# A change to a kernel

A Trainium2 kernel in raw Bass for eight cores. Each change is traced through the code before it is run; then its result is given, and at the end why.

## The inputs

From the reference program:

~~~python
D_MODEL = 2048
BATCH = 8
SEQ = 2048
DEPTH = 1
HEAD_DIM = 128
N_HEADS_TOTAL = D_MODEL // HEAD_DIM
N_FOX_HEADS = N_HEADS_TOTAL // 2
N_SWA_HEADS = N_HEADS_TOTAL - N_FOX_HEADS
N_SWA_KV_HEADS = max(1, N_SWA_HEADS // 4)
SWA_WINDOW = 128
Q_BLOCK = 128
D_FF = 4 * D_MODEL
ROPE_THETA = 10000.0
NORM_EPS = 1e-6
FOX_W = N_FOX_HEADS * HEAD_DIM
SWA_Q_W = N_SWA_HEADS * HEAD_DIM
SWA_KV_W = N_SWA_KV_HEADS * HEAD_DIM
MIX_W = FOX_W + SWA_Q_W
IN_SPLITS = [FOX_W, FOX_W, FOX_W, N_FOX_HEADS, SWA_Q_W, SWA_KV_W, SWA_KV_W]
IN_PROJ_W = sum(IN_SPLITS)
N_MOD = 6
kernel_name = "hymba_fox_swa_sink_hybrid"
def setup_inputs(seed: int = 0) -> dict:
    key = jax.random.key(seed)
    ks = jax.random.split(key, 16)
    f32 = jnp.float32
    D = D_MODEL
    def nrm(k, shape, s):
        return jax.random.normal(k, shape, f32) * s
    return {
        "x": nrm(ks[0], (BATCH, SEQ, D), 1.0),
        "c": nrm(ks[1], (BATCH, D), 1.0),
        "w_mod": nrm(ks[2], (DEPTH, D, N_MOD * D), D ** -0.5),
        "b_mod": nrm(ks[3], (DEPTH, N_MOD * D), 0.02),
        "g_pre_mix": 1.0 + nrm(ks[4], (DEPTH, D), 0.02),
        "g_post_mix": 1.0 + nrm(ks[5], (DEPTH, D), 0.02),
        "w_in": nrm(ks[6], (DEPTH, D, IN_PROJ_W), D ** -0.5),
        "b_forget": jax.random.uniform(ks[7], (DEPTH, N_FOX_HEADS), f32, 1.0, 5.0),
        "swa_sinks": nrm(ks[8], (DEPTH, N_SWA_HEADS), 0.5),
        "w_out": nrm(ks[9], (DEPTH, MIX_W, D), MIX_W ** -0.5),
        "g_pre_mlp": 1.0 + nrm(ks[10], (DEPTH, D), 0.02),
        "g_post_mlp": 1.0 + nrm(ks[11], (DEPTH, D), 0.02),
        "w_up": nrm(ks[12], (DEPTH, D, D_FF), D ** -0.5),
        "w_down": nrm(ks[13], (DEPTH, D_FF, D), D_FF ** -0.5),
    }
~~~

## The kernel

This version passes the check below. Parts that the changes do not touch are left out, as marked.

~~~python
import numpy as np
import ml_dtypes
import concourse.bass as bass
import concourse.mybir as mybir
from contextlib import ExitStack
from concourse.bass_utils import run_bass_kernel_spmd
F32 = mybir.dt.float32
BF16 = mybir.dt.bfloat16
AF = mybir.ActivationFunctionType
ALU = mybir.AluOpType
D = 2048
S = 2048
KC = 16
NT = 4
TS = 512
EPS = 1e-6
SCALE = 128 ** -0.5
# ... lines 18 to 42 left out
    def up(self, name, *key):
        s = self.sem(name)
        self.n[name] += 1
        self.value[(name,) + key] = self.n[name]
        return s, 1
    def up16(self, name, *key):
        s = self.sem(name)
        self.n[name] += 16
        self.value[(name,) + key] = self.n[name]
        return s, 16
    def at(self, name, *key):
        if self.known is None:
            return self.sem(name), 1
        return self.sem(name), self.known[(name,) + key]
# ... lines 57 to 85 left out
        self.n, self.bank, self.kind, self.w, self.t, self.idx, self.dst = n, n % 2, kind, w, t, idx, dst
        self.bias = None
def plan(orders):
# ... lines 89 to 98 left out
        x.bias = bias_of.get(x.n)
# ... lines 100 to 123 left out
    def bias(kind, w, idx):
# ... lines 125 to 368 left out
    def fox(segs, after=None):
# ... lines 370 to 478 left out
def program(nc, stack, known, T):
# ... lines 480 to 483 left out
    up, up16, at = M.up, M.up16, M.at
    B, bank = T["bufs"], T["banks"]
    mix, mixF, hT = B["mix"], B["mixF"], B["hT"]
# ... lines 487 to 507 left out
    ones, onesF, modT, bmod, gv, Av = B["ones"], B["onesF"], B["modT"], B["bmod"], B["gv"], B["Av"]
    sqb, accs = [B["sq0"], B["sq1"]], [B["acc0"], B["acc1"]]
    WO = [B[f"WO{i}"] for i in range(16)]
    Y = [B["Y0"], B["Y1"]]
    rots = [qrot, accs[0]]
# ... lines 513 to 518 left out
    def col(buf, i):
        return buf[:, i:i + 1]
# ... lines 521 to 527 left out
    before = {h: heads[i - 1] if i else None for i, h in enumerate(heads)}
# ... lines 529 to 538 left out
    GROUP = [[] for _ in range(KC)]
    for m in range(0, KC, 2):
        GROUP[1 + m // 2] += [("p1", m), ("p1", m + 1)]
    GROUP[1].insert(0, ("r1", 0))
    GROUP[10].append(("r2", 0))
    for i in range(5):
# ... lines 545 to 551 stand in the diff
                ins = pe.matmul(out, lhsT=tilesof(k), rhs=moving(k), start=k == 0, stop=k == KC - 1)
            return ins
        def rows(w, k):
            return weights[w[0]][w[1]][:, k * 128:k * 128 + 128]
        def stat(t, q):
# ... lines 557 to 608 left out
        def bank_ready(x):
# ... lines 610 to 613 left out
            elif x.bias:
# ... lines 615 to 645 left out
        def bias(kind, w, idx, n):
# ... lines 647 to 656 left out
            ins.then_inc(*up("bias", n))
        def vcol(p, w, b):
# ... lines 659 to 663 left out
            value_columns(b, w).then_inc(*up("bias", "v", p))
# ... lines 665 to 676 left out
        def qcol(h, b):
            pe.wait_ge(*(at("bias_out", "v", 1) if h == 0 else at("wv0", 3)))
            columns(bank[b][:, 0:1], lambda k: qh[h][:, k * 128:k * 128 + 128], 1, lambda k: col(shb, k)).then_inc(*up("bias", "q", h))
# ... lines 680 to 816 left out
        def total(s, acc, key):
            pe.wait_ge(*key)
            if s >= 3:
                pe.wait_ge(*(at("tmp", (s - 3) // 2, KC - 1) if s % 2 else at("y2", (s - 3) // 2, KC - 1)))
# ... lines 821 to 824 left out
            pe.matmul(sbank(s)[:, :], lhsT=onesF[:, :], rhs=acc[:, :], start=True, stop=True).then_inc(*up("total", s))
# ... lines 826 to 846 left out
    def scalar(act):
        def sq(t, q):
            i = 4 * t + q
            act.wait_ge(*at(f"x{'AB'[t % 2]}{q}", t))
# ... lines 851 to 853 left out
        def rstd_(t):
            b = bank[STAT_BANK[t]]
            act.wait_ge(*at("stat", 4 * t + 3))
            act.activation(out=b[:, :], in_=b[:, :], func=AF.Ln, bias=EPS, scale=1.0 / D).then_inc(*up("lnx", t))
# ... lines 858 to 860 left out
            act.activation(out=rstd[t % 2][:, :], in_=b[:, :], func=AF.Exp, scale=-0.5).then_inc(*up("rstd", t))
        def wout(t):
            act.wait_ge(*at("wv", t))
            act.activation(out=V["vX"][:, 4 * t:4 * t + 2, :], in_=bank[4][:, :].rearrange("p (a d) -> p a d", a=2),
                           func=AF.Copy).then_inc(*up("wv0", t))
            act.wait_ge(*at("fg", t))
            act.activation(out=lf[:, tok(t)], in_=bank[2][:, :], func=AF.Copy).then_inc(*up("wf", t))
            act.wait_ge(*at("wqk", t))
            act.activation(out=qT[0][:, tok(t)], in_=bank[WAVE_BANKS[t % 2][0]][:, :], func=AF.Copy, scale=SCALE).then_inc(*up("wq", t))
        def evac(x):
            if x.kind == "q":
                act.wait_ge(*at("pj", x.n, 3))
                o = qT[x.idx % 2][:, tok(x.t)]
                if x.idx < 2:
                    act.activation(out=o, in_=bank[x.bank][:, :], func=AF.Copy, scale=SCALE).then_inc(*up("pj_act", x.n))
                else:
                    if x.t == 0:
                        act.wait_ge(*at("bias_out", x.n))
                    act.activation(out=o, in_=bank[x.bank][:, :], func=AF.Identity, bias=col(bq, x.idx),
                                   scale=SCALE).then_inc(*up("pj_act", x.n))
            elif x.kind in ("sq", "sk"):
# ... lines 882 to 887 left out
                act.activation(out=rot[64:128, :], in_=bank[x.bank][0:64, :], func=AF.Copy).then_inc(*up("rot", x.n))
        def bias(kind, w, idx, n):
            if kind == "s":
                act.wait_ge(*at("bias_out", n))
                act.activation(out=bsw[0:64, idx:idx + 1], in_=bs[64:128, idx:idx + 1], func=AF.Copy)
                act.activation(out=bsw[64:128, idx:idx + 1], in_=bs[0:64, idx:idx + 1], func=AF.Copy).then_inc(*up("bsw", idx))
        def fgp(t):
# ... lines 895 to 897 left out
            act.activation(out=lf[0:8, tok(t)], in_=bank[5][0:8, :], func=AF.Exp, bias=bfg[0:8, 1:2], scale=-1.0).then_inc(*up("fge", t))
            act.wait_ge(*at("fge", t))
            act.activation(out=lf[0:8, tok(t)], in_=lf[0:8, tok(t)], func=AF.Ln, bias=1.0).then_inc(*up("lnf", t))
        def rope_tables():
            act.wait_ge(*at("tables", 7))
            act.activation(out=esink[:, :], in_=sinks[:, :], func=AF.Exp).then_inc(*up("esink"))
        def exp(st, b, p, c):
# ... lines 905 to 913 left out
            act.activation(out=P[p][:, c0:TS], in_=bank[b][:, c0:TS], func=AF.Exp,
                           bias=col(Ctok, kb * 8 + h)).then_inc(*up("probs", *st))
        def norm(h, j):
# ... lines 917 to 921 left out
            act.activation(out=rr[:, :], in_=rr[:, :], func=AF.Exp, scale=-1.0).then_inc(*up("inv", h, j))
        def sexp(g, kb, pair):
# ... lines 924 to 931 left out
            act.activation(out=P[(2 * kb + pair) % NPB][:, 0:2 * W], in_=bank[2 + pair][:, 0:2 * W], func=AF.Exp,
                           scale=SCALE).then_inc(*up("sprobs", g, kb, pair))
        def snorm(g, n):
# ... lines 935 to 938 left out
            act.activation(out=rb[:, :], in_=rb[:, :], func=AF.Exp, scale=-1.0).then_inc(*up("sinv", g, n))
        added = []
        def square(src, acc, first, key, done=None):
# ... lines 942 to 945 left out
            if i >= 2:
                act.wait_ge(*at("sq_added", *added[i - 2]))
            added.append(key)
# ... lines 949 to 952 left out
        def woevac(x):
            act.wait_ge(*at("pj_dve", x.n))
            square(Y[0][:, x.idx, :], accs[0], x.idx == 0, (0, 0, x.idx))
# ... lines 956 to 958 left out
        todo = dict(sq=sq, rstd=rstd_, wout=wout, evac=evac, bias=bias, fgp=fgp, rope_tables=rope_tables, exp=exp, norm=norm,
                    sexp=sexp, snorm=snorm, woevac=woevac)
        for what, *a in steps:
            if what in todo:
                todo[what](*a)
        def root(s):
            b = sbank(s)
# ... lines 966 to 972 stand in the diff
                    root(2 * t)
                elif what == "r2":
                    root(2 * t + 1)
                elif what == "p1":
                    act.wait_ge(*at("x1", t, i))
                    if i == 0 and t:
                        act.wait_ge(*at("total", 2 * t - 1))
                    elif i == 0:
# ... lines 981 to 991 stand in the diff
                for mm in ([m - 1] if 0 < m < KC - 1 else [m - 1, m] if m else []):
                    act.wait_ge(*at("out_y", (t - 1) * KC + mm))
                    if mm == 0:
                        act.wait_ge(*at("total", 2 * t - 2))
                    square(Y[t % 2][:, mm, :], accs[0], mm == 0, (t, 0, mm))
        mlp_scalar(act, square)
    def vector(dve):
        def chunk(m):
# ... lines 1000 to 1002 left out
            dve.tensor_tensor(out=col(modT, 16 + m), in0=bank[MOD_BANK][:, 0:1], in1=col(bmod, 16 + m), op=ALU.add).then_inc(*up("mod1", m))
            dve.wait_ge(*at("mod1", m))
            dve.scalar_tensor_tensor(out=Av[:, 0, m:m + 1], in0=col(modT, 16 + m), scalar=1.0, in1=gv[:, 0, m:m + 1],
                                     op0=ALU.add, op1=ALU.mult).then_inc(*up("a0", m))
        def z(t, k):
# ... lines 1008 to 1011 left out
            dve.scalar_tensor_tensor(out=hT[:, t, k, :], in0=xst[t % 2][:, k, :], scalar=Av[:, 0, k:k + 1], in1=rstd[t % 2][:, :],
                                     op0=ALU.mult, op1=ALU.mult).then_inc(*up("z", t, k))
# ... lines 1014 to 1018 left out
        def evac(x):
# ... lines 1020 to 1022 left out
            elif x.kind in ("v", "sv"):
# ... lines 1024 to 1028 left out
                else:
                    if x.idx == 0:
                        dve.wait_ge(*at("bias_out", x.n))
                    dve.tensor_tensor(out=o, in0=src, in1=bsv[:, :].unsqueeze(1).broadcast_to([128, 2, 256]),
                                      op=ALU.add).then_inc(*up("pj_dve", x.n))
        def rope(x):
# ... lines 1035 to 1043 left out
            dve.scalar_tensor_tensor(out=cs[:, :], in0=bank[x.bank][:, :], scalar=col(bs, bi), in1=cosT[:, sl], op0=ALU.add,
                                     op1=ALU.mult).then_inc(*up("pj_dve", x.n))
            dve.scalar_tensor_tensor(out=rot[:, :], in0=rot[:, :], scalar=col(bsw, bi), in1=sinT[:, sl], op0=ALU.add,
                                     op1=ALU.mult).then_inc(*up("rope", "sin", x.n))
# ... lines 1048 to 1050 left out
            dve.tensor_tensor(out=o, in0=cs[:, :], in1=rot[:, :], op=ALU.add).then_inc(*up("rope", i))
        def bias(kind, w, idx, n):
            b = bank[n % 2]
            dve.wait_ge(*at("bias", n))
            if kind == "s":
                ins = dve.tensor_copy(out=col(bs, idx), in_=b[:, 0:1])
            elif kind == "q":
                ins = dve.tensor_scalar(out=col(bq, idx), in0=b[:, 0:1], scalar1=SCALE, scalar2=None, op0=ALU.mult)
# ... lines 1059 to 1063 left out
        def vcol(p, w, b):
            dve.wait_ge(*at("bias", "v", p))
# ... lines 1066 to 1071 left out
        def fgp(t):
# ... lines 1073 to 1075 left out
            dve.tensor_tensor_scan(out=Cf[0:8, tok(t)], data0=rr[0:8, :], data1=lf[0:8, tok(t)],
                                   initial=Cf[0:8, t * TS - 1:t * TS] if t else 0.0, op0=ALU.mult, op1=ALU.add).then_inc(*up("cum", t))
        def qcol(h, b):
            dve.wait_ge(*at("bias", "q", h))
            dve.tensor_scalar(out=col(bq, h), in0=bank[b][:, 0:1], scalar1=SCALE, scalar2=None, op0=ALU.mult).then_inc(*up("bq", h))
            dve.wait_ge(*at("bq", h))
            dve.tensor_copy(out=col(bqb, h), in_=col(bq, h)).then_inc(*up("bq", "b", h))
# ... lines 1083 to 1085 left out
        def qkb(h, b):
# ... lines 1087 to 1089 left out
            dve.tensor_tensor(out=c, in0=c, in1=bank[b][:, 0:16].unsqueeze(2), op=ALU.add).then_inc(*up("ctok", "b", h))
# ... lines 1091 to 1093 left out
        def mod_fin(g):
# ... lines 1095 to 1098 left out
            dve.tensor_tensor(out=o, in0=src, in1=bb, op=ALU.add).then_inc(*up("mod_out", g))
            dve.wait_ge(*at("mod_out", g))
            if g == 0:
                dve.tensor_copy(out=shb[:, :], in_=modT[:, 0:16]).then_inc(*up("shb"))
            elif g == 2:
                dve.tensor_tensor(out=Av[:, 1, :], in0=modT[:, 32:48], in1=gv[:, 1, :], op=ALU.mult)
            elif g == 4:
                dve.scalar_tensor_tensor(out=Av[:, 2, :], in0=modT[:, 64:80], scalar=1.0, in1=gv[:, 2, :], op0=ALU.add,
                                         op1=ALU.mult)
            elif g == 5:
                dve.tensor_tensor(out=Av[:, 3, :], in0=modT[:, 80:96], in1=gv[:, 3, :], op=ALU.mult)
# ... lines 1110 to 1116 left out
        def norm(h, j):
# ... lines 1118 to 1120 left out
            dve.tensor_copy(out=accs[1][:, :], in_=bank[OUT_BANK][:, :]).then_inc(*up("os", h, j))
            dve.wait_ge(*at("os", h, j))
            dve.wait_ge(*at("inv", h, j))
            dve.tensor_tensor(out=mix[:, h, tok(j)], in0=accs[1][:, :], in1=rr[:, :], op=ALU.mult).then_inc(*up("mixw", h, j))
        def quads(b):
            return b[:, :].rearrange("p (a w) -> p a w", a=4)
        def spv(g, n):
# ... lines 1128 to 1135 left out
            dve.tensor_tensor(out=quads((rr, qrot)[n % 2]), in0=quads(bank[DEN_BANK]),
                              in1=esink[:, 4 * g:4 * g + 4].unsqueeze(2).broadcast_to([128, 4, 128]), op=ALU.add).then_inc(*up("sden", g, n))
        def snorm(g, n):
            dve.wait_ge(*at("sinv", g, n))
            dve.tensor_tensor(out=mix[:, 8 + 4 * g:12 + 4 * g, n * 128:n * 128 + 128], in0=quads(bank[5 - n % 2]),
                              in1=quads((rr, qrot)[n % 2]), op=ALU.mult).then_inc(*up("smul", g, n))
        def wob_(m):
            dve.wait_ge(*at("wob", m))
            dve.tensor_copy(out=col(wob, m), in_=bank[MOD_BANK][:, m:m + 1]).then_inc(*up("wobc", m))
        def woevac(x):
            dve.wait_ge(*at("pj", x.n, 1))
            dve.wait_ge(*at("wobc", x.idx))
            dve.tensor_scalar(out=Y[0][:, x.idx, :], in0=bank[x.bank][:, :], scalar1=col(wob, x.idx), scalar2=None,
                              op0=ALU.add).then_inc(*up("pj_dve", x.n))
# ... lines 1150 to 1154 left out
        todo = dict(chunk=chunk, z=z, wout=wout, evac=evac, rope=rope, bias=bias, vcol=vcol, fgb=fgb, fgp=fgp, qcol=qcol, fgt=fgt,
# ... lines 1156 to 1159 left out
        def norm_group(t, m):
            y, x = Y[t % 2], Y[(t + 1) % 2]
            for what, i in GROUP[m]:
                if what == "p1":
                    if i == 0:
                        dve.wait_ge(*at("root", 2 * t))
                    if i % 4 == 0:
                        dve.wait_ge(*at(f"xr{i // 4}", t))
                    if t + i:
                        dve.wait_ge(*at("x1", *((t, i - 1) if i else (t - 1, KC - 1))))
                    dve.wait_ge(*at("sq2", t, 0, i))
                    ins = dve.scalar_tensor_tensor(out=bank[4][:, :], in0=y[:, i, :], scalar=Av[:, 1, i:i + 1], in1=sbank(2 * t)[:, :],
                                                   op0=ALU.mult, op1=ALU.mult)
# ... lines 1173 to 1179 stand in the diff
                        dve.wait_ge(*at(f"x1s{i // 4}", t))
# ... lines 1181 to 1186 stand in the diff
                for mm in ([m - 1] if 0 < m < KC - 1 else [m - 1, m] if m else []):
                    i = (t - 1) * KC + mm
                    dve.wait_ge(*at("out", i))
# ... lines 1190 to 1203 stand in the diff
            if freed:
                pool.wait_ge(*at(*freed))
            if key[0] == "A":
                src = T["wA"][key[1]]
            else:
# ... lines 1209 to 1230 left out
        def add(acc, key, squared=None):
            i = len(added)
            pool.wait_ge(*at(*(squared or ("sq2",) + key)))
            if i:
                pool.wait_ge(*at("sq_added", *added[i - 1]))
            added.append(key)
            pool.tensor_tensor(out=acc[:, :], in0=acc[:, :], in1=sqb[i % 2][:, :], op=ALU.add).then_inc(*up("sq_added", *key))
# ... lines 1238 to 1243 left out
        def woevac(x):
            if x.idx:
                add(accs[0], (0, 0, x.idx))
        pool.dma_start(out=qh[0][:, :], in_=T["wA"][I_Q]).then_inc(*up16("qh0"))
        todo = dict(load=load, rm_start=rm_start, chunk=chunk, qh1=qh1, gate=gate, wo_load=wo_load, x_rest=x_rest, woevac=woevac)
        for what, *a in steps:
            if what in todo:
                todo[what](*a)
        def norm_group(t, m):
# ... lines 1253 to 1258 stand in the diff
                for mm in ([m - 1] if 0 < m < KC - 1 else [m - 1, m] if m else []):
                    if mm:
                        add(accs[0], (t, 0, mm))
        mlp_gpsimd(pool, add)
    def sync(sp):
        def x_tile(t, q):
            sp.dma_start(out=xst[t % 2][:, 4 * q:4 * q + 4, :], in_=T["xP"][t][:, 4 * q:4 * q + 4, :]).then_inc(*up16(f"x{'AB'[t % 2]}{q}", t))
# ... lines 1266 to 1298 left out
        def x_again(t, q):
            sp.dma_start(out=Y[(t + 1) % 2][:, 4 * q:4 * q + 4, :], in_=T["xP"][t][:, 4 * q:4 * q + 4, :]).then_inc(*up16(f"xr{q}", t))
# ... lines 1301 to 1307 left out
        sp.dma_start(out=cc[:, :], in_=T["c_col"]).then_inc(*up16("cc"))
        sp.dma_start(out=bmod[:, :], in_=T["b_modT"]).then_inc(*up16("params", 0))
        sp.dma_start(out=gv[:, :, :], in_=T["gvec"]).then_inc(*up16("params", 1))
# ... lines 1311 to 1317 left out
        def norm_group(t, m):
            for what, i in GROUP[m]:
                if what == "p1" and i % 4 == 3:
                    sp.wait_ge(*at("x1", t, i))
                    sp.dma_start(out=T["x1s"][t][:, i - 3:i + 1, :], in_=Y[t % 2][:, i - 3:i + 1, :]).then_inc(*up16(f"x1s{i // 4}", t))
                if what == "p2" and i % 4 == 3 and t + 1 < NT:
                    sp.wait_ge(*at("h2", t, i))
# ... lines 1325 to 1327 left out
        for t in range(1, NT):
# ... lines 1329 to 1331 left out
    UNITS = [(kind, Tt, g, j) for Tt in range(2) for g in range(4) for kind in "UD" for j in range(8)]
    NU = len(UNITS)
    ORDER = (3, 4, 1, 5, 2, 6, 7)
    OPERAND = {1: "A", 2: "C", 3: "11", 4: "22", 5: "B", 6: "21", 7: "12"}
# ... lines 1336 to 1340 left out
    xslot = sqb + [B[f"xs{i}"] for i in range(6)]
    B12, B21, B22, B11 = range(4)
    LAST_UP = 55
    def sets(n):
        b = 4 * (n % 2)
        return {"Z": bank[b], "Y": bank[b + 1], "X": bank[b + 2], "W": bank[b + 3]}
    def bank_of(n, i):
        return sets(n)[{3: "Z", 5: "Z", 4: "Y", 2: "Y", 1: "X", 7: "X", 6: "W"}[i]]
    def a_in(nm, p):
# ... lines 1350 to 1357 left out
        if nm == "A":
# ... lines 1359 to 1364 left out
    def out_block(u, ij):
        return y_at(2 * u[3] + int(ij[1]) - 1)[:, int(ij[0]) - 1, :]
    def y_at(m):
        return y[:, m if m < 4 else m + 4 if m < 12 else m - 8, :, :]
    def add_x(n):
        return range(3 * n - 3, 3 * n + (n == 5)) if 1 <= n < 6 else ()
# ... lines 1371 to 1400 stand in the diff
        if Tt and what == "A":
            dve.wait_ge(*at("st_in", p, 1))
        if Tt == 0 and what == "C" and p == 0:
            dve.wait_ge(*at("out", 2 * KC + 5))
        if what in "DE":
            dve.wait_ge(*at("in_sum", Tt, "C" if what == "D" else "B", p))
        o, a, b, op = {"A": ("A", "11", "22", ALU.add), "B": ("B", "11", "12", ALU.add), "C": ("C", "21", "22", ALU.add),
                       "D": ("21", "21", "11", ALU.subtract), "E": ("12", "12", "22", ALU.subtract)}[what]
        here = st_in if Tt else a_in
        dve.tensor_tensor(out=here(o, p), in0=here(a, p), in1=here(b, p), op=op).then_inc(*up("in_sum", Tt, what, p))
    def st_in(nm, p):
        if nm == "C":
            return stC[:, :]
        k, o = {"11": (0, 0), "21": (0, 1), "A": (0, 2), "12": (1, 0), "22": (1, 1), "B": (1, 2)}[nm]
# ... lines 1415 to 1417 left out
    def weight_sum(dve, n, i):
        if n >= NU:
            return
        w = raw[n % 2]
        for h in range(2):
            dve.wait_ge(*at(f"raw{n % 2}{h}", n))
        if n:
            dve.wait_ge(*at("prod", n - 1, i))
        a, b, op = {3: (B12, B22, ALU.subtract), 4: (B21, B11, ALU.subtract), 1: (B11, B22, ALU.add), 6: (B11, B12, ALU.add),
                    7: (B21, B22, ALU.add)}[i]
        dve.tensor_tensor(out=ws[i][:, :], in0=w[:, a, :], in1=w[:, b, :], op=op).then_inc(*up("wsum", n, i))
    def load_raw(pool, n, h):
        if n >= NU:
# ... lines 1431 to 1435 left out
    def mlp_tensor(pe):
        def bank_free(n, i):
# ... lines 1438 to 1440 left out
            if n == 1:
                pe.wait_ge(*{3: at("x1", 2, KC - 1), 4: at("y2", 1, KC - 1), 1: at("tmp", 2, KC - 1), 6: at("root", 6)}[i])
# ... lines 1443 to 1448 left out
            elif i == 1:
                pe.wait_ge(*(at("hidden", n - 2, "11") if kind == "U" else at("c11x", n - 2)))
                if n == 65:
                    pe.wait_ge(*at("root", 9))
            else:
                pe.wait_ge(*(at("hidden", n - 2, "22") if kind == "U" else at("c22w", n - 2)))
                if n in (8, 65):
                    pe.wait_ge(*at("root", 7 if n == 8 else 8))
        def product(n, i, pairs, begin=True, end=True):
# ... lines 1458 to 1461 left out
            for p in pairs:
                if n == 64 and i == 3 and p == 0:
                    for q in range(4):
                        pe.wait_ge(*at(f"x1s{q}", "reload"))
                if n == 0:
                    if i in (3, 4):
                        if p == 0 and i == 3:
                            pe.wait_ge(*at("h2", 1, KC - 1))
                    else:
                        pe.wait_ge(*at("in_sum", Tt, {"21": "D", "12": "E"}.get(nm, nm), p))
# ... lines 1472 to 1481 left out
                pe.wait_ge(*at("wsum", n, 7))
                pe.wait_ge(*at("sum134", n))
        def totals(s, acc, where, key):
            pe.wait_ge(*key)
            pe.matmul(where[:, :], lhsT=onesF[:, :], rhs=acc[:, :], start=True, stop=True).then_inc(*up("total", s))
# ... lines 1487 to 1493 stand in the diff
                totals(7, accs[1], w["W"], at("sq_added", 3, 1, KC - 1))
            if n == 64:
                pe.wait_ge(*at("c22w", n - 1))
                totals(8, accs[0], w["W"], at("sq_added", 63, "11"))
                pe.wait_ge(*at("c11x", n - 1))
                totals(9, accs[1], w["X"], at("sq_added", 63, "22"))
        for n, (kind, Tt, g, j) in enumerate(UNITS):
            if kind == "D" and j == 0:
                pe.wait_ge(*at("hid_sum", n - 2, "E"))
# ... lines 1503 to 1506 left out
                for i, key in ((4, ("hidden", n - 1, "22")), (3, ("hidden", n - 1, "11")), (1, ("hid_sum", n - 1, "A")), (6, ("hid_sum", n - 1, "D"))):
                    pe.wait_ge(*at(*key))
                    product(n, i, (7,), begin=False)
                for i, nm in ((5, "B"), (2, "C"), (7, "E")):
# ... lines 1511 to 1514 left out
            for i in ORDER:
                if i in (3, 4, 1, 6):
                    bank_free(n, i)
                    pe.wait_ge(*at("wsum", n, i))
                before(n, i)
# ... lines 1520 to 1527 stand in the diff
            act.wait_ge(*at("relu", n, ij))
            act.activation(out=hid(ij, UNITS[n][3]), in_=mid[:, :], func=AF.Square).then_inc(*up("hidden", n, ij))
        def tail_square(n, ij):
            u = UNITS[n]
            hf = int(ij[0]) - 1
            b = out_block(u, ij)
            act.wait_ge(*at(f"c{ij}", n))
            square(b, accs[hf], u[3] == 0 and ij in ("12", "21"), (n, ij))
            act.wait_ge(*at("sq2", n, ij))
            act.activation(out=b, in_=b, func=AF.Copy, scale=col(Av[:, 3, :], 2 * u[3] + int(ij[1]) - 1)).then_inc(*up("scaled", n, ij))
        def root(s, src, dst):
            act.wait_ge(*at("total", s))
            act.activation(out=src, in_=src, func=AF.Ln, bias=EPS, scale=1.0 / D).then_inc(*up("ln2", s))
            act.wait_ge(*at("ln2", s))
            act.activation(out=dst, in_=src, func=AF.Exp, scale=-0.5).then_inc(*up("root", s))
        def roots(n):
            w = sets(n + 1)
            if n == 0:
                root(6, w["W"][:, :], accs[0][:, :])
            if n == 7:
                root(7, w["W"][:, :], accs[1][:, :])
            if n == 64:
                root(8, w["W"][:, :], accs[0][:, :])
                root(9, w["X"][:, :], accs[1][:, :])
        def extra(n):
# ... lines 1553 to 1559 stand in the diff
                act.activation(out=h2t[:, i, :], in_=Y[1][:, i, :], func=AF.Identity, bias=col(modT, 48 + i),
                               scale=Av[:, 2, i:i + 1]).then_inc(*up("h2", 3, i))
        for n, (kind, Tt, g, j) in enumerate(UNITS):
            b, bp = sets(n), sets(n - 1)
            if n and UNITS[n - 1][0] == "U":
                act.wait_ge(*at("c11", n - 1))
# ... lines 1566 to 1571 left out
            act.activation(out=m3[:, :], in_=b["Z"][:, :], func=AF.Copy).then_inc(*up("m3", n))
            extra(n)
            if kind == "U":
                act.wait_ge(*at("prod", n, 5))
                act.wait_ge(*at("sum34", n))
# ... lines 1577 to 1583 stand in the diff
                relu_square(n, "21", b["Y"], m3)
                act.wait_ge(*at("c22", n))
                relu_square(n, "22", uv, b["W"])
            elif g == 3:
                if j == 0:
                    act.wait_ge(*(at("fin", 31) if Tt else at("st_out", 7, 1)))
# ... lines 1590 to 1606 stand in the diff
            if g:
                dve.wait_ge(*at("c11", n - 16))
                return
            if Tt:
                dve.wait_ge(*at(f"stored{j // 2}", 0, 7))
            elif j == 0:
                dve.wait_ge(*at("x1late", KC - 1))
            elif 2 <= j < 6:
                dve.wait_ge(*at("h2", 3, 4 * (j - 2) + 3))
            elif j == 6:
                dve.wait_ge(*at("h2st3", 3))
        def c11(n):
# ... lines 1619 to 1628 left out
            dve.tensor_tensor(out=o, in0=b["X"][:, :], in1=acc, op=ALU.add).then_inc(*up("c11x", n))
            dve.wait_ge(*at("c11x", n))
            dve.tensor_tensor(out=o, in0=o, in1=b["Z"][:, :], op=ALU.subtract).then_inc(*up("c11", n))
        def c22(n):
# ... lines 1633 to 1643 left out
            dve.tensor_tensor(out=o, in0=b["W"][:, :], in1=acc, op=ALU.add).then_inc(*up("c22w", n))
# ... lines 1645 to 1647 left out
            dve.tensor_tensor(out=o, in0=o, in1=b["Y"][:, :], op=ALU.subtract).then_inc(*up("c22", n))
        def c12(n, ij):
            u, b = UNITS[n], sets(n)["Z" if ij == "12" else "Y"]
            dve.wait_ge(*at("prod", n, 5 if ij == "12" else 2))
            o = out_block(u, ij)
            if u[2]:
                dve.wait_ge(*at(f"c{ij}", n - 16))
                dve.tensor_tensor(out=o, in0=b[:, :], in1=o, op=ALU.add).then_inc(*up(f"c{ij}", n))
            else:
                dve.tensor_copy(out=o, in_=b[:, :]).then_inc(*up(f"c{ij}", n))
        def sum134(n):
# ... lines 1659 to 1664 left out
            dve.tensor_tensor(out=uv[:, :], in0=sets(n)["X"][:, :], in1=sv[:, :], op=ALU.add).then_inc(*up("sum134", n))
        def sum34(n):
# ... lines 1667 to 1675 left out
            dve.tensor_tensor(out=sv[:, :], in0=sets(n)["Y"][:, :], in1=m3[:, :], op=ALU.add).then_inc(*up("sum34", n))
        def hid_sum(n, what):
            j = UNITS[n][3]
            o, a, b, op = {"A": ("A", "11", "22", ALU.add), "B": ("B", "11", "12", ALU.add), "C": ("C", "21", "22", ALU.add),
                           "D": ("21", "21", "11", ALU.subtract), "E": ("12", "12", "22", ALU.subtract)}[what]
            dve.wait_ge(*at("hidden", n, "22" if what == "C" else "11"))
            if what in "DE":
                dve.wait_ge(*at("hid_sum", n, "C" if what == "D" else "B"))
            dve.tensor_tensor(out=hid(o, j), in0=hid(a, j), in1=hid(b, j), op=op).then_inc(*up("hid_sum", n, what))
        def extra(n):
            for i in add_x(n):
                if i == 0:
                    dve.wait_ge(*at("root", 6))
                dve.wait_ge(*at("sq2", 3, 0, i))
                dve.scalar_tensor_tensor(out=Y[1][:, i, :], in0=Y[1][:, i, :], scalar=Av[:, 1, i:i + 1], in1=accs[0][:, :],
                                         op0=ALU.mult, op1=ALU.mult).then_inc(*up("tmp", 3, i))
# ... lines 1692 to 1705 stand in the diff
            first_down = kind == "D" and j == 0
            if n:
                c11(n - 1)
            if first_down:
                hid_sum(n - 1, "C")
                weight_sum(dve, n, 6)
                for what in "ADBE":
                    hid_sum(n - 1, what)
                weight_sum(dve, n, 7)
            elif n:
                weight_sum(dve, n, 7)
                weight_sum(dve, n, 6)
# ... lines 1718 to 1724 left out
            if kind == "D" and g:
                b = out_block(UNITS[n], "11")
                dve.wait_ge(*at("c11", n - 16))
                dve.tensor_tensor(out=b, in0=b, in1=sv[:, :], op=ALU.add).then_inc(*up("y_s", n))
# ... lines 1729 to 1731 left out
                dve.tensor_tensor(out=b, in0=b, in1=uv[:, :], op=ALU.add).then_inc(*up("y_u", n))
            weight_sum(dve, n + 1, 3)
            weight_sum(dve, n + 1, 4)
            if kind == "D":
                if g == 0:
                    y_free(n)
                c12(n, "12")
            weight_sum(dve, n + 1, 1)
            if kind == "D":
                c12(n, "21")
            extra(n)
# ... lines 1743 to 1757 stand in the diff
        def norm(n):
            for i in add_x(n):
                if i % 4 == 0:
                    pool.wait_ge(*at(f"xr{i // 4}", 3))
                pool.wait_ge(*at("tmp", 3, i))
                pool.tensor_tensor(out=Y[1][:, i, :], in0=Y[1][:, i, :], in1=Y[0][:, i, :], op=ALU.add).then_inc(*up("x1late", i))
            for i in norm_in(n):
                if i == 0:
                    pool.wait_ge(*at("root", 7))
                if i % 4 == 0:
                    pool.wait_ge(*at(f"x1s{i // 4}", 3))
                pool.tensor_tensor(out=Y[1][:, i, :], in0=Y[1][:, i, :], in1=accs[1][:, :], op=ALU.mult).then_inc(*up("pool_mul", "h2", i))
        def finish(n):
            for c in finished(n):
                b = y_at(c // 2)[:, c % 2, :]
                if c < 2:
                    pool.wait_ge(*at("root", 8 + c))
                    pool.wait_ge(*at("scaled", 63, "11"))
                pool.tensor_tensor(out=b, in0=b, in1=accs[c % 2][:, :], op=ALU.mult).then_inc(*up("pool_mul", "y", c))
                pool.wait_ge(*at(xs_sem(c), "x1", c))
                pool.wait_ge(*at("pool_mul", "y", c))
                pool.tensor_tensor(out=b, in0=b, in1=xs_of(c)[:, :], op=ALU.add).then_inc(*up("fin", c))
        for n, (kind, Tt, g, j) in enumerate(UNITS):
            if last_group(n - 1) and n:
                add(accs[0], (n - 1, "11"))
            if n + 2 < NU:
                pool.wait_ge(*at("wsum", n, 7 if n == 0 or kind == "D" and j == 0 else 6))
                load_raw(pool, n + 2, 0)
            finish(n)
            for i in add_x(n - 1):
                if i:
                    add(accs[1], (3, 1, i))
            if n + 2 < NU:
                pool.wait_ge(*at("prod", n, 2))
                load_raw(pool, n + 2, 1)
            if last_group(n):
                for ij in ("12", "21", "22"):
                    if j or ij == "22":
                        add(accs[int(ij[0]) - 1], (n, ij))
            norm(n)
# ... lines 1798 to 1807 stand in the diff
            sp.dma_start(out=T["x1s"][3][:, 4 * q:4 * q + 4, :], in_=Y[1][:, 4 * q:4 * q + 4, :]).then_inc(*up16(f"x1s{q}", 3))
        for q in range(4):
            sp.wait_ge(*at("h2", 3, 4 * q + 3))
            sp.dma_start(out=T["h2s"][1][:, 4 * q:4 * q + 4, :], in_=h2t[:, 4 * q:4 * q + 4, :]).then_inc(*up16("h2st3", q))
        sp.wait_ge(*at("h2st2", 3))
        sp.wait_ge(*at("h2st3", 3))
        for p in range(8):
            if p:
                sp.wait_ge(*at("st_out", p - 1, 1))
            for hf in range(2):
                sp.dma_start(out=stA[:, :, hf * TS:hf * TS + TS], in_=T["h2s"][hf][:, 2 * p:2 * p + 2, :]).then_inc(*up16("st_in", p, hf))
            sp.wait_ge(*at("in_sum", 1, "E", p))
# ... lines 1820 to 1823 left out
        for q in range(3):
            k = (0, 6, 11, 16)
            sp.dma_start(out=mix[:, k[q]:k[q + 1], 0:3 * TS], in_=T["a1"][:, k[q]:k[q + 1], :]).then_inc(*up16(f"x1s{q}", "reload"))
        sp.dma_start(out=B["sC"][:, :, :], in_=T["c1"]).then_inc(*up16("x1s3", "reload"))
        def x_load(c):
            if c == 0:
                sp.wait_ge(*at("sq_added", 63, "11"))
            if c == 2:
                sp.wait_ge(*at("prod", 63, 7))
            if c >= 8:
                sp.wait_ge(*at("fin", xs_before(c)))
            sp.dma_start(out=xs_of(c)[:, :], in_=T["x1s"][c % 2][:, c // 2, :]).then_inc(*up16(xs_sem(c), "x1", c))
        for c in range(8):
            x_load(c)
# ... lines 1838 to 1869 stand in the diff
        block.vector(vector)
        block.gpsimd(gpsimd)
        block.sync(sync)
    return M.value
def _consts():
# ... lines 1875 to 1901 left out
def _build(known):
    nc = bass.Bass("TRN2", target_bir_lowering=False, dynamic_dma_scratch_size=SCRATCH)
    T = {}
    def din(name, shape, dt=F32):
        T[name] = nc.dram_tensor(name, list(shape), dt, kind="ExternalInput").ap()
# ... lines 1907 to 1909 left out
    din("wMB", [D, 5 * D])
# ... lines 1911 to 1927 left out
    T["outP"] = nc.dram_tensor("outP", [4, 128, KC, TS], F32, kind="ExternalOutput").ap()
    T["crow"] = nc.dram_tensor("crow", [8, S], F32).ap()
    T["x1s"] = nc.dram_tensor("x1s", [4, 128, KC, TS], F32).ap()
    T["h2s"] = nc.dram_tensor("h2s", [2, 128, KC, TS], BF16).ap()
    T["a1"] = nc.dram_tensor("a1", [128, KC, 3 * TS], BF16).ap()
    T["c1"] = nc.dram_tensor("c1", [128, 8, TS], BF16).ap()
    B = {}
    def buf(name, off, dims, dt):
        B[name] = nc.alloc_sbuf_tensor_at(name, [128] + list(dims), dt, offset=BASE + off)
# ... lines 1937 to 2035 left out
    with ExitStack() as stack:
        T["banks"] = [stack.enter_context(nc.psum_tensor(f"bank{i}", [128, 512], F32)) for i in range(8)]
# ... lines 2038 to 2085 left out
~~~

## The check

Each version is built for the chip and then run in the instruction-level simulator with its race detector on. The run must end, and the outputs must be finite and agree with the reference within bounds. A version can fail by a data race, a semaphore race, a deadlock, NaN or inf, wrong values, a read of memory that it has not written, or a refusal by the build. The simulator fills memory that was never written with NaN and refuses most reads of bytes that still belong to an earlier tile.

## Change 1, to the kernel above

~~~diff
--- before.py
+++ after.py
@@ -545,7 +545,7 @@
         GROUP[11 + i] += [("p2", m) for m in range(KC * i // 5, KC * (i + 1) // 5)]
     def sbank(s):
         return bank[(5, 6, 7)[s % 3]]
-    FC = list(range(64))
+    POOL_HALF = (5,)
     def tensor(pe):
         def columns(out, tilesof, n, moving):
             for k in range(KC):
@@ -966,7 +966,7 @@
             act.wait_ge(*at("total", s))
             act.activation(out=b[:, :], in_=b[:, :], func=AF.Ln, bias=EPS, scale=1.0 / D).then_inc(*up("ln2", s))
             act.wait_ge(*at("ln2", s))
-            act.activation(out=b[:, :], in_=b[:, :], func=AF.Exp, scale=-0.5).then_inc(*up("root", s))
+            act.activation(out=(accs[1] if s in POOL_HALF else b)[:, :], in_=b[:, :], func=AF.Exp, scale=-0.5).then_inc(*up("root", s))
         def norm_group(t, m):
             for what, i in GROUP[m]:
                 if what == "r1":
@@ -981,11 +981,12 @@
                         act.wait_ge(*at("mixw", 7, 3))
                     square(Y[t % 2][:, i, :], accs[1], i == 0, (t, 1, i))
                 else:
-                    act.wait_ge(*at("y2", t, i))
+                    pooled = 2 * t + 1 in POOL_HALF
+                    act.wait_ge(*(at("pool_mul", t, i) if pooled else at("y2", t, i)))
                     if t == 2 and i == 0:
                         act.wait_ge(*at("out", 2 * KC + 3))
                     act.activation(out=h2w[:, i, :] if t == 2 else mix[:, i, tok(t)], in_=Y[t % 2][:, i, :], func=AF.Identity,
-                                   bias=col(modT, 48 + i)).then_inc(*up("h2", t, i))
+                                   bias=col(modT, 48 + i), scale=Av[:, 2, i:i + 1] if pooled else 1.0).then_inc(*up("h2", t, i))
         for t in range(1, NT):
             for m in range(KC):
                 norm_group(t - 1, m)
@@ -1173,7 +1174,7 @@
                     ins.then_inc(*(up("tmp", t, i)))
                     dve.wait_ge(*(at("tmp", t, i)))
                     dve.tensor_tensor(out=y[:, i, :], in0=bank[4][:, :], in1=x[:, i, :], op=ALU.add).then_inc(*up("x1", t, i))
-                elif what == "p2":
+                elif what == "p2" and 2 * t + 1 not in POOL_HALF:
                     if i == 0:
                         dve.wait_ge(*at("root", 2 * t + 1))
                     if i % 4 == 0:
@@ -1181,6 +1182,10 @@
                     ins = dve.scalar_tensor_tensor(out=y[:, i, :], in0=y[:, i, :], scalar=Av[:, 2, i:i + 1], in1=sbank(2 * t + 1)[:, :],
                                                    op0=ALU.mult, op1=ALU.mult)
                     ins.then_inc(*up("y2", t, i))
+        early = [lambda p=p: sum_in(dve, 0, "A", p) for p in range(8)]
+        for i in (3, 4, 1, 6, 7):
+            early.append(lambda i=i: weight_sum(dve, 0, i))
+        early += [lambda w=w, p=p: sum_in(dve, 0, w, p) for w in "BC" for p in range(8)]
         for t in range(1, NT):
             for m in range(KC):
                 norm_group(t - 1, m)
@@ -1190,14 +1195,9 @@
                     dve.wait_ge(*at("x1", t - 1, mm))
                     dve.tensor_scalar(out=Y[t % 2][:, mm, :], in0=bank[i % 4][:, :], scalar1=col(wob, mm), scalar2=None,
                                       op0=ALU.add).then_inc(*up("out_y", i))
-                if t == NT - 1 and m == 9:
-                    for p in range(8):
-                        sum_in(dve, 0, "A", p)
-                if t == NT - 1 and m == 10:
-                    weight_sum(dve, 0, 3)
-                    weight_sum(dve, 0, 4)
-                    for p in range(4):
-                        sum_in(dve, 0, "B", p)
+                if t == NT - 1 and m >= 9:
+                    for f in early[4 * (m - 9):4 * (m - 8) if m < KC - 1 else None]:
+                        f()
         mlp_vector(dve)
     def gpsimd(pool):
         def load(ring, slot, idx, key, freed):
@@ -1253,6 +1253,13 @@
             for what, i in GROUP[m]:
                 if what == "p1" and i:
                     add(accs[1], (t, 1, i))
+                if what == "p2" and 2 * t + 1 in POOL_HALF:
+                    if i == 0:
+                        pool.wait_ge(*at("root", 2 * t + 1))
+                    if i % 4 == 0:
+                        pool.wait_ge(*at(f"x1s{i // 4}", t))
+                    b = Y[t % 2][:, i, :]
+                    pool.tensor_tensor(out=b, in0=b, in1=accs[1][:, :], op=ALU.mult).then_inc(*up("pool_mul", t, i))
         for t in range(1, NT):
             for m in range(KC):
                 norm_group(t - 1, m)
@@ -1371,30 +1378,30 @@
     def norm_in(n):
         return range(*{8: (0, 6), 9: (6, 12), 10: (12, 16)}.get(n, (0, 0)))
     def finished(n):
-        if 65 <= n < 70:
-            return range(3 * (n - 65), 3 * (n - 64) + (n == 69))
-        return range(16 + 2 * (n - 70), 18 + 2 * (n - 70)) if 70 <= n < 78 else ()
+        return range(2 * n - 130 + min(n - 65, 2), 2 * n - 128 + min(n - 64, 2)) if 65 <= n < 80 else ()
     def last_group(n):
         return UNITS[n][0] == "D" and UNITS[n][2] == 3
     def xs_of(c):
-        return xslot[c % 8 if c < 16 else c % 2]
+        return xslot[c % 8 if c < 8 else c % 2]
     def xs_sem(c):
-        i = c % 8 if c < 16 else c % 2
+        i = c % 8 if c < 8 else c % 2
         return f"x{'AB'[i // 4]}{i % 4}"
     def xs_before(c):
-        return c - 8 if c < 16 else (8 + c % 2 if c < 18 else c - 2)
-    xlast = [mixF[:, 2 * i:2 * i + 2, 0, :] for i in range(8)] + [B["xsC"][:, i, :, :] for i in range(2)] + [B["xsR"][:, i, :, :] for i in range(2)]
-    def x_sem(m):
-        return f"xr{m // 4 if m < 10 else 3}" if m < 12 else f"xB{m - 12}"
-    def x_in(m):
-        return at(x_sem(m), "last", (3, 7, 9, 11)[min(m // 4 if m < 10 else 3, 3)] if m < 12 else m, 1)
+        return c % 2 if c < 10 else c - 2
+    BLOCKS = [(m, 1) for m in range(KC)] + [(m, 0) for m in range(KC)]
     IN_BANK = [c for c in range(32) if c % 3 == 2]
+    xlast = [mixF[:, i, 0, :] for i in range(16)] + [B["xsC"][:, i, h, :] for i in range(2) for h in range(2)] + [B["xsR"][:, i, h, :] for i in range(2) for h in range(2)]
     def x_bank(c):
         return bank[(2, 3, 4, 5, 6, 7)[IN_BANK.index(c) % 6]]
-    def x_sbuf(c):
-        return xlast[c // 2 % 12][:, c % 2, :]
+    def last_block(c):
+        m, hf = BLOCKS[c]
+        return y_at(m)[:, hf, :]
     def x_added(c):
         return at("last", c) if c in IN_BANK else at("fin", "last", c)
+    def x_sem(c):
+        return f"xr{c // 8 if c < 20 else 3}" if c < 24 else f"x{'AB'[(c - 24) // 4]}{c % 4}"
+    def x_in(c):
+        return at(x_sem(c), "last", c if c >= 24 else 23 if c >= 20 else min(c // 8 * 8 + 7, 19))
     def sum_in(dve, Tt, what, p):
         if Tt == 0 and what == "A" and p == 0:
             dve.wait_ge(*at("h2", 1, KC - 1))
@@ -1487,7 +1494,7 @@
         def extra(n):
             w = sets(n + 1)
             if n == 0:
-                pe.wait_ge(*at("y2", 2, KC - 1))
+                pe.wait_ge(*at("root", 5))
                 totals(6, accs[0], w["W"], at("sq_added", 3, 0, KC - 1))
             if n == 7:
                 pe.wait_ge(*at("hidden", n - 1, "22"))
@@ -1520,8 +1527,8 @@
                 product(n, i, range(8))
                 if i == 6:
                     extra(n)
-        for s in (10, 11):
-            totals(s, accs[s - 10], bank[s - 10], at("sq_added", NU - 1, ("22", "11")[11 - s]))
+        for s, ij in ((11, "22"), (10, "11")):
+            totals(s, accs[s - 10], bank[s - 10], at("sq_added", NU - 1, ij))
     def mlp_scalar(act, square):
         def relu_square(n, ij, src, mid):
             act.activation(out=mid[:, :], in_=src[:, :], func=AF.Relu).then_inc(*up("relu", n, ij))
@@ -1553,7 +1560,7 @@
             for i in add_x(n - 1):
                 act.wait_ge(*at("x1late", i))
                 if i == 0:
-                    act.wait_ge(*at("total", 5))
+                    act.wait_ge(*at("h2", 2, KC - 1))
                 square(Y[1][:, i, :], accs[1], i == 0, (3, 1, i))
             for i in norm_in(n - 1):
                 act.wait_ge(*at("pool_mul", "h2", i))
@@ -1577,7 +1584,7 @@
                 if (Tt, g, j) == (0, 0, 2):
                     act.wait_ge(*at("h2st2", 3))
                 if Tt and g == 0 and j in (6, 7):
-                    act.wait_ge(*at("fin", 15))
+                    act.wait_ge(*at("fin", 7))
                 relu_square(n, "12", b["Z"], m3)
                 act.wait_ge(*at("prod", n, 2))
                 act.wait_ge(*at("hidden", n, "12"))
@@ -1590,17 +1597,17 @@
                 for ij in ("12", "21", "22"):
                     tail_square(n, ij)
             roots(n)
+        root(11, bank[1][:, :], bank[1][:, :])
         tail_square(NU - 1, "11")
-        for s in (10, 11):
-            root(s, bank[s - 10][:, :], bank[s - 10][:, :])
+        root(10, bank[0][:, :], bank[0][:, :])
         for c in IN_BANK:
             i = IN_BANK.index(c)
-            act.wait_ge(*x_in(c // 2))
+            act.wait_ge(*x_in(c))
             if i >= 6:
                 act.wait_ge(*at("last", IN_BANK[i - 6]))
             elif i >= 2:
                 act.wait_ge(*at("c11", NU - 1))
-            act.activation(out=x_bank(c)[:, :], in_=x_sbuf(c), func=AF.Copy).then_inc(*up("x_bank", c))
+            act.activation(out=x_bank(c)[:, :], in_=xlast[c % 24], func=AF.Copy).then_inc(*up("x_bank", c))
     def mlp_vector(dve):
         def y_free(n):
             kind, Tt, g, j = UNITS[n]
@@ -1692,14 +1699,8 @@
             if staged(n) is not None:
                 for what in "ABCDE":
                     sum_in(dve, 1, what, staged(n))
-        for what in "BCDE":
-            if what == "B":
-                weight_sum(dve, 0, 1)
-            if what == "D":
-                weight_sum(dve, 0, 6)
-            if what == "E":
-                weight_sum(dve, 0, 7)
-            for p in range(4 if what == "B" else 0, 8):
+        for what in "DE":
+            for p in range(8):
                 sum_in(dve, 0, what, p)
         for n, (kind, Tt, g, j) in enumerate(UNITS):
             after_up = n > 0 and UNITS[n - 1][0] == "U"
@@ -1743,15 +1744,17 @@
             c22(n)
         c11(NU - 1)
         dve.wait_ge(*at("root", 11))
-        dve.wait_ge(*at("scaled", NU - 1, "11"))
         def add_bank(c):
-            b = y_at(c // 2)[:, c % 2, :]
+            b = last_block(c)
             dve.wait_ge(*at("x_bank", c))
             dve.wait_ge(*at("rmul", c))
             dve.tensor_tensor(out=b, in0=b, in1=x_bank(c)[:, :], op=ALU.add).then_inc(*up("last", c))
         for c in range(32):
-            b = y_at(c // 2)[:, c % 2, :]
-            dve.tensor_tensor(out=b, in0=b, in1=bank[c % 2][:, :], op=ALU.mult).then_inc(*up("rmul", c))
+            b = last_block(c)
+            if c == 16:
+                dve.wait_ge(*at("root", 10))
+                dve.wait_ge(*at("scaled", NU - 1, "11"))
+            dve.tensor_tensor(out=b, in0=b, in1=bank[BLOCKS[c][1]][:, :], op=ALU.mult).then_inc(*up("rmul", c))
             if c - 1 in IN_BANK:
                 add_bank(c - 1)
     def mlp_gpsimd(pool, add):
@@ -1798,10 +1801,10 @@
         add(accs[0], (NU - 1, "11"))
         for c in range(32):
             if c not in IN_BANK:
-                b = y_at(c // 2)[:, c % 2, :]
-                pool.wait_ge(*x_in(c // 2))
+                b = last_block(c)
+                pool.wait_ge(*x_in(c))
                 pool.wait_ge(*at("rmul", c))
-                pool.tensor_tensor(out=b, in0=b, in1=x_sbuf(c), op=ALU.add).then_inc(*up("fin", "last", c))
+                pool.tensor_tensor(out=b, in0=b, in1=xlast[c % 24], op=ALU.add).then_inc(*up("fin", "last", c))
     def mlp_sync(sp):
         for q in range(4):
             sp.wait_ge(*at("x1late", 4 * q + 3))
@@ -1838,32 +1841,28 @@
         for c in range(32):
             sp.wait_ge(*at("fin", c))
             sp.dma_start(out=T["outP"][c % 2][:, c // 2, :], in_=y_at(c // 2)[:, c % 2, :]).then_inc(*up16(f"stored{c // 8}", 0, c % 8))
-            if c < 10:
-                x_load(c + 8)
-            elif c >= 16 and c < 30:
+            if c >= 6 and c < 30:
                 x_load(c + 2)
-        def last_load(m):
-            if m == 0:
+        def last_load(c):
+            if c == 0:
                 sp.wait_ge(*at("prod", NU - 9, 7))
-            if m == 10:
+            if c == 20:
                 sp.wait_ge(*at("prod", NU - 2, 7))
                 sp.wait_ge(*at("wsum", NU - 2, 7))
-            if m >= 12:
-                for c in (2 * m - 24, 2 * m - 23):
-                    sp.wait_ge(*(at("x_bank", c) if c in IN_BANK else at("fin", "last", c)))
-            for hf in range(2):
-                sp.dma_start(out=xlast[m % 12][:, hf, :], in_=T["x1s"][2 + hf][:, m, :]).then_inc(*up16(x_sem(m), "last", m, hf))
-        for m in range(12):
-            last_load(m)
-        for m in range(KC):
-            sp.wait_ge(*x_added(2 * m))
-            sp.wait_ge(*x_added(2 * m + 1))
-            sp.dma_start(out=T["outP"][2][:, m, :], in_=y_at(m)[:, 0, :]).then_inc(*up16(f"stored{m // 4}", 1, m, 0))
-            sp.dma_start(out=T["outP"][3][:, m, :], in_=y_at(m)[:, 1, :]).then_inc(*up16(f"stored{m // 4}", 1, m, 1))
-            if m + 12 < KC:
-                last_load(m + 12)
+            if c >= 24:
+                sp.wait_ge(*(at("x_bank", c - 24) if c - 24 in IN_BANK else at("fin", "last", c - 24)))
+            m, hf = BLOCKS[c]
+            sp.dma_start(out=xlast[c % 24], in_=T["x1s"][2 + hf][:, m, :]).then_inc(*up16(x_sem(c), "last", c))
+        for c in range(24):
+            last_load(c)
+        for c in range(32):
+            m, hf = BLOCKS[c]
+            sp.wait_ge(*x_added(c))
+            sp.dma_start(out=T["outP"][2 + hf][:, m, :], in_=last_block(c)).then_inc(*up16(f"stored{c // 8}", 1, c))
+            if c + 24 < 32:
+                last_load(c + 24)
         for q in range(4):
-            sp.wait_ge(*at(f"stored{q}", 1, 4 * q + 3, 1))
+            sp.wait_ge(*at(f"stored{q}", 1, 8 * q + 7))
     with nc.Block() as block:
         block.tensor(tensor)
         block.scalar(scalar)
~~~

### Trace

1. The hunks in diff order.
- `FC` goes; `POOL_HALF = (5,)` arrives.
- `root(5)` writes its Exp to `accs[1]` rather than bank 7.
- `h2` for t=2 waits on `pool_mul` and takes `scale=Av[:, 2, i]`.
- The vector engine skips `p2` for t=2. A list `early` moves sums A, B, C and all five weight sums of unit 0 into m = 9..15.
- The Pool multiplies `Y[0]` by `accs[1]` for t=2.
- `finished`, `xs_of`, `xs_sem`, `xs_before` change. `BLOCKS`, `xlast`, `last_block`, `x_sem`, `x_in` are new or rewritten.
- The tensor engine's wait before total 6 becomes `root` 5. Totals 11 and 10 swap.
- The scalar engine waits `h2(2,15)` before reusing `accs[1]`, waits `fin` 7 instead of 15, and its tail order swaps.
- The vector engine loses the B, C and weight sum prologue. Its tail runs by `last_block`.
- The Pool and sync tails follow the new block order, and the `x_load` schedule changes.

2. `root(5)`: is `accs[1]` free for its result? `root` waits on `total` 5, the matmul whose `rhs` is that accumulator, so its last reader is done. The Pool's product waits `root` at 2·2+1 = 5. The next writer is `square(Y[1][:, i, :], accs[1], i == 0, (3, 1, i))`, which now waits `h2(2,15)`; that `h2` waited on `pool_mul(2,15)`, the last read. Old `total` 5 would not have covered this; the new wait does.

3. Pool product on `Y[0]`, i = 0, 8, 15. It writes over x1 in place. Root 5 implies that all squares of (2,1,i) were added. The DMA store to `x1s` also reads those bytes, and the line `pool.wait_ge(*at(f"x1s{i // 4}", t))` at i = 0, 4, 8, 12 covers it. Both inputs are SBUF, so the Pool may read them; the Trainium skill's PSUM page rules out Pool access to PSUM, which is why the root leaves bank 7. The value is (y·rstd)·Av + shift, equal to the former one.

4. Bank 7 (`sbank(5)`, also `sets(1)["W"]`): total 6 writes it after `root` 5, whose Exp is the last reader of bank 7. Closed. Other printed uses of `y2` name t=0 or 1: `total(4)` asks `(4-3)//2 = 0`, and `bank_free` asks `y2(1,15)`. No printed wait needs a missing `y2(2,·)`.

5. `early` has 8 + 5 + 16 = 29 entries. m=9 takes 0..3, m=10 takes 4..7, m=11 takes weight sums 3, 4, 1, 6, m=12 takes 7 and B0..B2, m=15 takes 24..28. Every entry runs once. C0 is entry 21, at m=14, after `out` 37 has been waited for. Key `wsum(0,7)` stays last of unit 0, which the Pool's wait for n=0 requires. Whether `ws[1]`, `ws[6]` and `ws[7]` overlay something alive at m=11 or 12 depends on buffer offsets that are left out.

6. `finished(n)` by hand. n=65: range(0, 3). n=66: range(3, 6). n=67: range(6, 8). n=68: range(8, 10). n=77: 24+2 = 26 to 28. n=78: 28 to 30. n=79: 30 to 32. All 32 blocks are covered once. The former schedule ended at n=77 with 30 and 31. Does anything rely on that end?

7. Consumers of the finished blocks: sync waits `fin(c)` and stores with `stored{c // 8}`, key (0, c % 8). So `stored3`, key (0,7), is block 31. Its waiter is `y_free`: `if Tt: dve.wait_ge(*at(f"stored{j // 2}", 0, 7))`. `UNITS` runs Tt, g, kind, j, so Tt=1 g=0 has U at 64..71 and D at 72..79. At n=72 the wait is `stored0` (blocks 0..7, Pool units 65..67); at 74 `stored1` (8..15, units 68..71); at 76 `stored2` (16..23, units 72..75); at 78 (j=6) `stored3` (24..31, units 76..79).

8. Can the Pool reach `finish(79)` while the vector engine sits in unit 78? The Pool's loop for n=79 has n+2 = 81 < 128, so it first runs `pool.wait_ge(*at("wsum", n, 7 if n == 0 or kind == "D" and j == 0 else 6))`. Unit 79 is D with j=7, so it waits `wsum(79, 6)`. `finish(n)` comes after that wait and the raw load.
 The vector engine issues weight sum 6 of unit 79 in its own iteration 79: `elif n:` then `weight_sum(dve, n, 7)` and `weight_sum(dve, n, 6)`. Iteration 78 issues ahead only `weight_sum(dve, n + 1, 3)`, `4` and `1`, and `y_free(n)` stands between 4 and 1.
 The chain therefore closes: vector unit 78 waits for the store of block 31; that store waits `fin(31)`; `fin(31)` waits on the Pool behind `wsum(79,6)`; and that sum is behind the vector engine's wait. The Trainium skill's PSUM page calls these queues strict FIFO, so nothing slips past.

9. Could the semaphore reach its value otherwise? `stored3` gets 16 per DMA, and (0,7) is the eighth, 128. The other increments under that name, key (1, c), belong to the tail stores, long afterwards. Blocks 28 and 29 do get through, since `wsum(78,6)` precedes `y_free(78)`, leaving the count at 96. In the former version `finish(77)` needed only `wsum(77,6)`, issued before the wait in unit 78, so no cycle existed.

10. Remaining places. `x_load`: c=8 and 9 wait `fin` 0 and 1, c=10 waits `fin` 8, into slots c % 2; sync calls it at c+2 after `fin(c)`, so the slot reader is done. `fin` 7 at n=70 and 71 follows `finish(67)`. In the tail, blocks 0..15 are half 1, scaled before `root` 11 on the scalar engine; block 16 waits `root` 10 and `scaled(NU-1,"11")`. Loads 24..31 reuse slots 0..7 after the readers of c-24. `x_in` for 20..23 asks 23, the last on `xr3`. These orders hold.

11. Weighing: the early weight sums have an unseen memory placement, a mere possibility. The cycle at unit 78 between the vector engine, Pool and sync holds on every schedule, from printed lines alone. The forecast is that the run stops there with the Pool waiting on `wsum(79,6)` and the vector engine on `stored3`.

Verdict before the run: it deadlocks (chance of passing: 4 in 100).

### Result

The version deadlocked.

~~~text
DeadlockException: Deadlock detected!
simulate(): machine quiescent with 5 timeline(s) still parked — deadlock:
  Core 0: DVE waits for SP, SP waits for PL, PL waits for DVE.
  Core 0: DVE is stuck at I-27785 (EventSemaphore, just before kernel.py:1664): stored3 (Sem249) is 96 and must be >= 128. SP I-32310 (DMACopy, kernel.py:1843) would add 16, but comes 1 instruction after I-32309, where SP is stuck; 9 more instructions would add to it.
  Core 0: SP is stuck at I-32309 (EventSemaphore, just before kernel.py:1843): fin (Sem225) is 30 and must be >= 31. PL I-31571 (TensorTensor, kernel.py:1782) would add 1, but comes 5 instructions after I-31566, where PL is stuck; 23 more instructions would add to it.
  Core 0: PL is stuck at I-31566 (EventSemaphore, just before kernel.py:1442): wsum (Sem176) is 397 and must be >= 400. DVE I-27791 (TensorTensor, kernel.py:1435) would add 1, but comes 6 instructions after I-27785, where DVE is stuck; 242 more instructions would add to it.
  Core 0: ACT is stuck at I-20772 (EventSemaphore, just before kernel.py:1579): prod (Sem178) is 555 and must be >= 561. PE I-13974 (Matmult, kernel.py:1480) would add 1, but comes 8 instructions after I-13966, where PE is stuck; 340 more instructions would add to it.
  Core 0: PE is stuck at I-13966 (EventSemaphore, just before kernel.py:1480): wsum (Sem176) is 397 and must be >= 398. DVE I-27791 (TensorTensor, kernel.py:1435) would add 1, but comes 6 instructions after I-27785, where DVE is stuck; 242 more instructions would add to it.
~~~

## Trying a fix

Step 8 found it: the DVE needs `stored3` at 128 (block 31), SP needs `fin` at 31 (block 30), and PL needs `wsum` at 400, `wsum(79, 6)`, which the DVE issues later. `finished` must place blocks 30 and 31 no later than unit 78.

~~~diff
--- before.py
+++ after.py
@@ -1379,5 +1379,5 @@
         return range(*{8: (0, 6), 9: (6, 12), 10: (12, 16)}.get(n, (0, 0)))
     def finished(n):
-        return range(2 * n - 130 + min(n - 65, 2), 2 * n - 128 + min(n - 64, 2)) if 65 <= n < 80 else ()
+        return range(2 * n - 130 + min(n - 65, 4), 2 * n - 128 + min(n - 64, 4)) if 65 <= n < 79 else ()
     def last_group(n):
         return UNITS[n][0] == "D" and UNITS[n][2] == 3
~~~

Units 65 to 68 finish three blocks each and 69 to 78 two each, 32 in all. `finish(78)` needs `wsum(78, 6)`, issued before `y_free(78)`, and the failed run already passed that point. The loads depend only on earlier `fin` counts, so two slots suffice. Block 7 still ends at 67, before the `fin` 7 wait. The risk left is a fault in the rewritten tail, which never ran; its printed orders hold. Chance of passing: 88 in 100.

The patched version passed the check.

The run confirms the patch (not run on a chip): `finish(78)` ends at block 31, and the tail, with every other line of the change, passes alongside. It cures the fault and adds no wait. It gives up part of the two-per-unit spread: units 67 and 68 now finish three blocks. The forecast's "depend only on earlier `fin` counts" holds from block 8; `x_load` waits for `sq_added` at c=0 and for `prod(63, 7)` at c=2.

## Why change 1 failed

The deciding rule comes from the code and the message: an item that a waiter needs must not stand behind work which that same waiter issues later. The PSUM page adds strict FIFO for the Vector and GpSimd queues. Before the change, the two `range` lines of `finished` ended at n=77, behind a weight sum issued before the wait in unit 78. The same waits would hang a chip (not run).

The trace in hindsight. The forecast was right. Step 8 decided it, tying `fin(31)` to `wsum(79,6)` behind the vector engine's wait, and step 9's count of 96 held. The result settles that the cycle is met before any fault from the early weight sums, whose placement in steps 5 and 11 rested on buffer offsets left out. The patched version keeps the early sums unchanged and passed, so the check found no fault in them. Step 10's tail orders, also kept, passed with it.

To carry over. When work is respread over loop iterations, check that no item's new iteration is gated by an event that a waiter for that item, directly or through another engine, issues only after its wait.
